# A change to a kernel

A Trainium2 kernel in raw Bass. Each change is traced through the code before it is run; then its result is given, and at the end why.

## The inputs

From the reference program:

~~~python
D_MODEL = 2048
BATCH = 1
SEQ = 256
DEPTH = 1
DEC_BATCH = 8
DEC_SEQ = 1
PAST_LEN = 2048
PAGE_SIZE = 128
N_META = 16
N_HEADS = 8
DK = D_MODEL // 16
DV = D_MODEL // N_HEADS
D_CONV = D_MODEL
CONV_W = 3
D_FF = 11 * D_MODEL // 4
CHUNK = 128
EPS = 1e-6
D_IN_PROJ = 4 * D_CONV + 2 * N_HEADS * DK + 3 * N_HEADS * DV + 2 * N_HEADS
kernel_name = 'hybrid_shortconv_mlstm_decoder_step'
_drawn_inputs = setup_inputs
def setup_inputs(seed: int = 0) -> dict:
    key = jax.random.key(seed)
    ks = jax.random.split(key, 20)
    def nrm(k, shape, scale):
        return jax.random.normal(k, shape, jnp.float32) * scale
    return {
        'x_prompt': nrm(ks[0], (BATCH, SEQ, D_MODEL), 1.0),
        'x_sample': nrm(ks[1], (DEC_BATCH, DEC_SEQ, D_MODEL), 1.0),
        'state_mlstm_C': nrm(ks[2], (DEPTH, DEC_BATCH, N_HEADS, DK, DV), DK ** -0.5),
        'state_mlstm_n': nrm(ks[3], (DEPTH, DEC_BATCH, N_HEADS, DK), DK ** -0.5),
        'state_mlstm_m': nrm(ks[4], (DEPTH, DEC_BATCH, N_HEADS), 1.0),
        'state_shortconv': nrm(ks[5], (DEPTH, DEC_BATCH, CONV_W - 1, D_CONV), 0.5),
        'state_ffnconv': nrm(ks[6], (DEPTH, DEC_BATCH, CONV_W - 1, 2 * D_FF), 0.5),
        'meta_tokens': nrm(ks[7], (N_META, D_MODEL), 1.0),
        'norm1_g': 1.0 + nrm(ks[8], (DEPTH, D_MODEL), 0.02),
        'w_in': nrm(ks[9], (DEPTH, D_MODEL, D_IN_PROJ), D_MODEL ** -0.5),
        'b_if': jnp.concatenate([nrm(ks[10], (DEPTH, N_HEADS), 0.1),
                                 3.0 + nrm(ks[11], (DEPTH, N_HEADS), 0.5)], axis=-1),
        'w_shortconv': nrm(ks[12], (DEPTH, CONV_W, D_CONV), CONV_W ** -0.5),
        'w_out': nrm(ks[13], (DEPTH, D_MODEL, D_MODEL), D_MODEL ** -0.5),
        'norm2_g': 1.0 + nrm(ks[14], (DEPTH, D_MODEL), 0.02),
        'w_up': nrm(ks[15], (DEPTH, D_MODEL, 2 * D_FF), D_MODEL ** -0.5),
        'w_ffconv': nrm(ks[16], (DEPTH, CONV_W, 2 * D_FF), CONV_W ** -0.5),
        'w_down': nrm(ks[17], (DEPTH, D_FF, D_MODEL), D_FF ** -0.5),
        'norm_f_g': 1.0 + nrm(ks[18], (D_MODEL,), 0.02),
    }
def setup_inputs(seed=0):
    import zlib
    import numpy as np
    out = dict(_drawn_inputs(seed))
    spreads = {}
    factors = {'norm2_g': 2.904, 'norm_f_g': 2.826}
    for name, (base, spread) in spreads.items():
        noise = np.random.default_rng([zlib.crc32(name.encode()), seed]).standard_normal(out[name].shape)
        drawn = base * np.exp(spread * noise) if base else spread * noise
        out[name] = __import__('jax').numpy.asarray(drawn.astype(out[name].dtype))
    for name, factor in factors.items():
        out[name] = (out[name] * factor).astype(out[name].dtype)
    return out
~~~

## The kernel

This version passes the check below. Parts that the changes do not touch are left out, as marked.

~~~python
import numpy as np
import concourse.bass as bass
from concourse import mybir
from contextlib import ExitStack
def hybrid_decoder_step(nc, ins, outs, scratch_rows, scratch_v, scratch_q):
    f32, f32r = mybir.dt.float32, mybir.dt.float32r
    ALU, ACT = mybir.AluOpType, mybir.ActivationFunctionType
    (x_prompt, x_sample, state_C, state_n, state_m, state_sconv, state_fconv, meta, norm1_g,
     w_in, b_if, w_sconv, w_out, norm2_g, w_up, w_fconv, w_down, norm_f_g) = ins
    (y_prompt, y_sample, p_C, p_n, p_m, p_sconv, p_fconv,
     s_C, s_n, s_m, s_sconv, s_fconv) = outs
    P = 128
    D = w_in.shape[1]
    NMETA = meta.shape[0]
    SEQ = x_prompt.shape[1]
    NS = x_sample.shape[0]
    H = state_C.shape[2]
    DK, DV = state_C.shape[3], state_C.shape[4]
    DFF = w_down.shape[1]
    EPS = 1e-6
    KSCALE = DK ** -0.5
    KT = D // P
    FT = DFF // P
    TP = NMETA + SEQ
    NT = TP + NS
    CW = w_sconv.shape[1]
    C0 = NMETA - 2 * (CW - 1)
    M0 = NMETA - (CW - 1)
    NCU = NT - C0
    NM = NT - M0
    PM = TP - M0
    NF = NT - NMETA
    MW = (NM + 3) // 4 * 4
    T2 = TP - 2 * P
    TL = NT - 2 * P
    NLAST = CW - 1 + NS
    OU, OC, OB = 0, D, 2 * D
    OQ = 3 * D
    OK = OQ + H * DK
    OV = OK + H * DK
    OO = OV + H * DV
    OIF = OO + H * DV
    OGA = OIF + 2 * H
    OGB = OGA + D
    GS = P // NS
    JG = DK // GS
    QC = DV + 8
    PB = 6 * KT + CW * 2 * FT + 8
    KU = 8
    RING = 4
    HST = 5
    PST = 6
    CH = 2
    FC = FT // CH
    DOWN_UNITS = ((0, 8), (8, 8), (16, FC - 16))
    HEAD_U = 32
    U_B = H * HEAD_U
    U_C = U_B + 2 * KT
    U_CH = 4 * FC + 3 * KT
    S_B = U_B // 2
    S_C = S_B + KT
    S_CH = 2 * FC + KT
    U_END = U_C + CH * U_CH
    R_EM, R_ES, R_DEC, R_W, RW = PM, 2 * PM, 2 * PM + NS, 2 * PM + 2 * NS, 2 * PM + 3 * NS
# ... lines 65 to 67 left out
    WG = W2 + T2
    WN = WG + 3
    Q2P, Q3P, Q4P = 32, 64, 96
    TK = Q3P + T2
    GF = 32
    Q = 32
    NQ = P // Q
    FR = NS * (CW - 1) * 2 * FT
    WR = CW * 2 * FT
    whole = WR // Q * Q
    FB = (2 * FT + Q - 1) // Q
    LAST = 16 * (4 * NQ + 2)
    GR = GF + H
    GL = 2 * GF
    GM = GL + GR
    ctx = ExitStack()
    with ctx:
        def sb(name, shape, dt=f32):
            return ctx.enter_context(nc.sbuf_tensor(name, shape, dt))
        def sem(name):
            return ctx.enter_context(nc.semaphore(name))
        xres = sb("xres", [P, KT, NT])
# ... lines 90 to 94 left out
        ident = sb("ident", [P, P])
        ones = sb("ones", [P, P])
# ... lines 97 to 107 left out
        acc = sb("acc", [P, NM])
# ... lines 109 to 113 left out
        REGION = (nc.sbuf_usable_end - base - 64) // 32 * 32
        sb("region", [P, REGION // 4])
        cursor = [0]
        def at(name, shape, dt=f32):
            size = int(np.prod(shape[1:])) * 4
            size = (size + 31) // 32 * 32
            t = nc.alloc_sbuf_tensor_at(name, shape, dt, offset=base + cursor[0])
            cursor[0] += size
            assert cursor[0] <= REGION, (name, cursor[0])
            return t
        HEAD = (2 * KT * MW * 4 - 2 * KT * NM * 4 + 511) // 512 * 512 + 2 * KT * NM * 4
# ... lines 125 to 223 left out
        sqs = at("sqs", [P, NM])
        cursor_co = cursor[0]
        co = at("co", [P, NLAST, Q])
        cursor[0] = cursor_co + NLAST * FB * Q * 4
        rm2 = at("rm2", [P, NM])
        rt2 = at("rt2", [P, NM])
        zs = at("zs", [P, 2, NM])
        cz = at("cz", [P, 2, NF])
        sg = at("sg", [P, NF])
        gg = at("gg", [P, NF])
        hid = at("hid", [P, NF])
        x3 = at("x3", [P, 2, NF])
        xg3 = at("xg3", [P, 2, 2 * P])
        rfs = at("rfs", [P, 9])
        each = at("each", [NS, P])
        rs = at("rs", [P, 1])
        rf, rfm, rfr = rfs[:, 0:3], rfs[:, 3:6], rfs[:, 6:9]
        cursor[0] += (448 - cursor[0]) % 512
        hh_b = cursor[0]
        fx = at("fx", [P, FR // Q, Q])
        fct = at("fct", [P, NS, CW - 1, 2 * FT])
        tmp_f = at("tmp_f", [P, 2 * FT, NS])
        wfx = at("wfx", [P, WR // Q + 1, Q])
        hh_end = cursor[0]
        cursor[0] = 0
        hl = at("hl", [P, FC, NF], f32r)
        cursor[0] = hh_b
# ... lines 251 to 258 left out
        bank = [ctx.enter_context(nc.psum_tensor(f"strip{i}", [P, 512], f32)) for i in range(RING)]
        aux = [ctx.enter_context(nc.psum_tensor(f"aux{i}", [P, 512], f32)) for i in range(4)]
# ... lines 261 to 296 left out
        h_step, hs_step, n_step = sem("h_step"), sem("hs_step"), sem("n_step")
        dec_done, kv_ready, c_updated, sacc_step = sem("dec_done"), sem("kv_ready"), sem("c_updated"), sem("sacc_step")
        cu_done, conv_step, a_done, ag_done, p_gate, b_done, mixed, mix_split = (
            sem("cu_done"), sem("conv_step"), sem("a_done"), sem("ag_done"), sem("p_gate"),
            sem("b_done"), sem("mixed"), sem("mix_split"))
        sig_a, sig_o, sig_b = sem("sig_a"), sem("sig_o"), sem("sig_b")
        sq_done, acc_done, x2g_step, acc_clear = (
            sem("sq_done"), sem("acc_done"), sem("x2g_step"), sem("acc_clear"))
        last_turned, r2_spread, r2_step, r2_root = (
            sem("last_turned"), sem("r2_spread"), sem("r2_step"), sem("r2_root"))
        fconv_step, sig_f, gg_done, hid_done, hid_split = (
            sem("fconv_step"), sem("sig_f"), sem("gg_done"), sem("hid_done"), sem("hid_split"))
        each_done, s_turned, x3_step, y_turned, y_copied, ssqf_done, rf_step, rf_root, y_done, y1_done = (
            sem("each_done"), sem("s_turned"), sem("x3_step"), sem("y_turned"), sem("y_copied"), sem("ssqf_done"), sem("rf_step"),
            sem("rf_root"), sem("y_done"), sem("y1_done"))
        up_turned, pads_clear = sem("up_turned"), sem("pads_clear")
        last_stored, up_stored, moved, stored = sem("last_stored"), sem("up_stored"), sem("moved"), sem("stored")
        x_bank = (bank[2], bank[3], aux[2], aux[3], aux[0], aux[1])
        block = ctx.enter_context(nc.Block())
        def used(u):
            return u + 1 + RING
        def out_of(s):
            return s + 1 + RING
        def col(c, j):
            return vecs[:, bass.ds(c * KT + j, 1)]
        @block.sync
        def _(sp):
            x_t = [(0, NMETA, P, x_prompt[0, 0:P - NMETA, :]),
                   (1, 0, P, x_prompt[0, P - NMETA:2 * P - NMETA, :]),
                   (2, 0, T2, x_prompt[0, 2 * P - NMETA:SEQ, :])]
            sp.sem_inc(lo_done, RING)
            def load_x(q):
                for j, a, b, src in x_t:
                    c = slice(q * D // 4, (q + 1) * D // 4)
                    sp.dma_start(x_tok[a:b, j, c], src[:, c]).then_inc(x_in[q], 16)
            def load(u, slot, src, kk):
                sp.wait_ge(lo_done, u + 1)
                sp.dma_start(w_raw[:, slot, 0:kk * P].rearrange("p (k n) -> p k n", k=kk),
                             src).then_inc(unit_landed[slot], 16)
# ... lines 336 to 339 left out
            def load_strip(u, i, view, c):
                for h in range(2):
                    load(u + h, (i + h) % RING, view[:, h * KU:(h + 1) * KU, bass.ds(c, P)], KU)
            def front(n):
                for s, c in enumerate((OQ + n * DK, OK + n * DK, OV + n * DV, OV + n * DV + P)):
                    load_strip(n * HEAD_U + 2 * s, 2 * s, w_in_v, c)
            def first_front():
                def first_unit(s, h, c):
                    load(2 * s + h, 2 * s + h, w_in_v[:, h * KU:(h + 1) * KU, c:c + P], KU)
                def third_unit(slot, c, h, done, value):
                    sp.wait_ge(done, value)
                    sp.dma_start(w_raw[:, slot, :].rearrange("p (k n) -> p k n", k=KU),
                                 w_in_v[:, h * KU:(h + 1) * KU, c:c + P]).then_inc(unit_landed[slot], 16)
# ... lines 353 to 378 left out
            def back(n):
                for jj in range(2):
                    for s, o in enumerate((OU, OC, OB, OGA, OO, OGB)):
                        load_strip(n * HEAD_U + 8 + 12 * jj + 2 * s, 2 * s, w_in_v, n * DV + o + jj * P)
# ... lines 383 to 403 left out
            for i, c in enumerate((slice(0, P), slice(P, D // 2), slice(D // 2, D))):
                sp.wait_ge(y_done, i + 1)
                sp.dma_start(y_prompt[0, 0:P, c], yt[:, 0, c]).then_inc(stored, 16)
            sp.wait_ge(y_done, 4)
            sp.dma_start(y_sample[:, 0, :].rearrange("b (m c) -> m b c", c=P), ys[:, :]).then_inc(stored, 16)
        @block.gpsimd
        def _(g):
            g.memset(ident[:, :], 0.0).then_inc(const_done, 1)
            g.memset(ones[:, :], 1.0).then_inc(const_done, 1)
            g.wait_ge(const_done, 2)
            g.affine_select(out=ident[:, :], in_=ident[:, :], compare_op=ALU.not_equal, fill=1.0,
                            base=0, pattern=[[-1, P]], channel_multiplier=1).then_inc(const_done, 1)
            g.memset(acc[:, :], 0.0).then_inc(const_done, 1)
            g.memset(msq[:, :], 1.0).then_inc(msq_clear, 1)
            g.memset(b_row[:, :], 0.0).then_inc(const_done, 1)
# ... lines 419 to 463 left out
            def spread(lo, n):
                return vecs[:, lo:lo + n].unsqueeze(2).broadcast_to([P, n, NS])
# ... lines 466 to 470 left out
            def conv_state():
                g.wait_ge(f_ready, 3)
                fcv = fct[:, :, :, :].rearrange("p b t f -> p t f b")
                g.tensor_tensor(pre_f[:, :, :], fcv[:, 0], spread(6 * KT, 2 * FT), ALU.mult).then_inc(pre_step, 1)
                g.wait_ge(pre_step, 3)
                g.tensor_tensor(tmp_f[:, :, :], fcv[:, 1], spread(6 * KT + 2 * FT, 2 * FT), ALU.mult)\
                 .then_inc(pre_step, 1)
                g.wait_ge(pre_step, 5)
                g.tensor_tensor(pre_f[:, :, :], pre_f[:, :, :], tmp_f[:, :, :], ALU.add).then_inc(pre_step, 1)
            dec = rb[:, R_DEC:R_DEC + NS]
            def back(n, first=False):
                s0 = n * 16
                j0 = n * 2
# ... lines 484 to 489 left out
                g.tensor_tensor(wsc[:, :], rb[:, R_W:R_W + NS], scale_t[:, :], ALU.mult).then_inc(wsc_done, 1)
                g.tensor_tensor(qkd[:, :, 2], dec, ones[:, 0:NS], ALU.mult).then_inc(qkd_done, 1)
                g.wait_ge(evacuated, out_of(s0 + 1))
                g.tensor_tensor(qkd[:, :, 0], q_t[:, PM:NM], ones[:, 0:NS], ALU.mult).then_inc(qkd_done, 1)
                g.wait_ge(wsc_done, n + 1)
                g.tensor_tensor(qkd[:, :, 1], tails[:, T2:T2 + NS], wsc[:, :], ALU.mult).then_inc(qkd_done, 1)
# ... lines 496 to 506 left out
                for jj in range(2):
# ... lines 508 to 513 left out
                    if jj == 0:
                        ps = n * PST
                        g.wait_ge(p_done, n + 1)
                        g.tensor_tensor(wx[:, Q1:PM], pt[:, Q1:PM], pt[:, W1:W2], ALU.add).then_inc(psum_step, 1)
                        g.tensor_tensor(wx[:, 0:Q1], pt[:, 0:Q1], ones[:, 0:Q1], ALU.mult).then_inc(psum_step, 1)
                        g.tensor_tensor(wx[:, PM:NM], q_t[:, PM:NM], sn[:, :], ALU.mult).then_inc(psum_step, 1)
                        g.wait_ge(psum_step, ps + 1)
                        g.tensor_tensor(wx[:, Q2:PM], wx[:, Q2:PM], pt[:, W2:WG], ALU.add).then_inc(psum_step, 1)
                        g.wait_ge(psum_step, ps + 4)
                        g.tensor_tensor(p_hi[:, :], wx[:, 0:NM], ones[:, 0:1].broadcast_to([P, NM]), ALU.mult).then_inc(psum_step, 1)
                        g.wait_ge(psum_step, ps + 5)
                        g.tensor_tensor(p_lo[:, :], wx[:, 0:NM], p_hi[:, :].bitcast(f32), ALU.subtract).then_inc(psum_step, 1)
                        g.wait_ge(vb_in, n * 32 + 32)
                        for jp in range(JG // 2):
# ... lines 528 to 531 left out
                            g.tensor_tensor(kv[:, :, :], vg[:, :].unsqueeze(1).broadcast_to([P, 2, DV]),
                                            kw_p.unsqueeze(2).broadcast_to([P, 2, DV]), ALU.mult).then_inc(kv_ready, 1)
                            g.wait_ge(kv_ready, n * (JG // 2) + (jp + 1))
                            if jp == 0:
# ... lines 536 to 558 left out
            def store_last(q):
                p0 = q * Q
                c = slice(p0, p0 + Q)
                g.dma_start(p_sconv[0, 0].rearrange("t (j q c) -> q j t c", q=NQ, c=Q)[q],
                            co[p0:p0 + KT, 0:CW - 1, :]).then_inc(last_stored, 16)
                g.dma_start(s_sconv[0, :, CW - 2, :].rearrange("b (j q c) -> q j b c", q=NQ, c=Q)[q],
                            co[p0:p0 + KT, CW - 1:, :]).then_inc(last_stored, 16)
                g.dma_start(s_n[0, :, :, c].rearrange("b h c -> h b c"),
                            co[p0 + KT:p0 + KT + H, CW - 1:, :]).then_inc(last_stored, 16)
                g.dma_start(p_n[0, 0, :, c], co[p0 + KT:p0 + KT + H, 0, :]).then_inc(last_stored, 16)
# ... lines 569 to 571 left out
            for m in range(KT):
                g.wait_ge(sq_done, m + 2)
                g.wait_ge(acc_done, m + 1)
                g.tensor_tensor(acc[:, :], acc[:, :], sqs[:, :], ALU.add).then_inc(acc_done, 1)
                if m == 0:
                    g.wait_ge(mix_split, 2 * KT)
# ... lines 578 to 582 left out
                    g.dma_start(wfx[p, WR // Q, :], wf_r[WR - Q:WR, p]).then_inc(fconv_in, 16)
                if m == 9:
                    conv_state()
                if m == 10:
                    g.wait_ge(last_turned, 1)
                    mr = slice(KT + H, KT + H + 1)
                    g.dma_start(s_m[0], co[mr, CW - 1:, 0:H]).then_inc(last_stored, 16)
                    g.dma_start(p_m[0], co[mr, 0, 0:H]).then_inc(last_stored, 16)
                if m in range(11, 11 + NQ):
                    store_last(m - 11)
            g.wait_ge(r2_spread, 1)
            g.memset(acc[:, :], 0.0).then_inc(acc_clear, 1)
            g.memset(rfm[:, :], 1.0).then_inc(acc_clear, 1)
            g.tensor_tensor(each[:, :].rearrange("p (m b) -> p m b", b=NS), ident[0:NS, 0:NS].unsqueeze(1).broadcast_to([NS, KT, NS]),
                            ones[0:NS, :].rearrange("p (m b) -> p m b", b=NS), ALU.mult).then_inc(each_done, 1)
            with g.Fori(0, FT) as f:
                g.wait_ge(sig_f, f + 1)
                g.tensor_tensor(gg[:, :], sg[:, :], cz[:, 0, :], ALU.mult).then_inc(gg_done, 1)
                g.wait_ge(fconv_step, f * 10 + 10)
                g.wait_ge(gg_done, f + 1)
                g.tensor_tensor(hid[:, :], gg[:, :], cz[:, 1, :], ALU.mult).then_inc(hid_done, 1)
            def store_up(q, e):
                p0 = q * Q
                w = min(Q, 2 * FT - e * Q)
                f = slice(e * Q, e * Q + w)
                g.dma_start(p_fconv[0, 0].rearrange("t (f q c) -> q f t c", q=NQ, c=Q)[q, f],
                            uo[p0:p0 + w, 0:CW - 1, e, :]).then_inc(up_stored, 16)
                g.dma_start(s_fconv[0, :, CW - 2, :].rearrange("b (f q c) -> q f b c", q=NQ, c=Q)[q, f],
                            uo[p0:p0 + w, CW - 1:, e, :]).then_inc(up_stored, 16)
            g.wait_ge(acc_clear, 1)
            for m in range(KT, 2 * KT - 1):
                g.wait_ge(sq_done, m + 2)
                g.wait_ge(acc_done, m + 1)
                g.tensor_tensor(acc[:, 0:NF], acc[:, 0:NF], sqs[:, 0:NF], ALU.add).then_inc(acc_done, 1)
                if m == KT:
                    g.wait_ge(up_turned, 1)
# ... lines 619 to 621 left out
        def _(act):
            def split_hi(u, slot, n16):
                act.wait_ge(unit_landed[slot], n16)
                act.wait_ge(unit_used, u + 1)
                act.activation(w_hi[:, slot, :], w_raw[:, slot, :], ACT.Copy).then_inc(hi_done, 1)
            def step(n, per, base_u, i):
                u4 = n * per + (base_u + i + RING)
                split_hi(u4, i % RING, n * (16 * per // RING) + 16 * ((base_u + i) // RING + 2))
            act.dma_start(var_rows[0:KT, :], norm1_g[0].rearrange("(j p) -> j p", p=P)).then_inc(norm_in, 16)
            act.dma_start(x_tok[0:NMETA, 0, :], meta).then_inc(ends_in, 16)
            act.dma_start(x_tok[T2:TL, 2, :], x_sample[:, 0, :]).then_inc(ends_in, 16)
            act.wait_ge(norm_turned, 1)
            act.activation(vecs[:, 0:KT], aux[0][:, 0:KT], ACT.Copy).then_inc(copied, 1)
            act.wait_ge(copied, 1)
            for k in range(KT):
# ... lines 637 to 643 left out
                for kept in (k - 2, k) if k % 4 == 3 else ():
                    act.wait_ge(xl_done, kept + 1)
                    act.activation(xres[:, kept, :], x_bank[kept % 6][:, 0:NT], ACT.Copy).then_inc(x_copied, 1)
                if k == 7:
                    act.wait_ge(hi_done, 2)
                    split_hi(1, 1, 16)
            act.wait_ge(hi_done, 4)
            def squares(j):
                r = P if j < 2 else TL
                if j > 0:
                    act.wait_ge(ssq_done, j)
                act.activation(sq_junk[0:r, :], x_tok[0:r, j, :], ACT.Square, accum_out=ssq[0:r, j:j + 1])\
                 .then_inc(ssq_done, 1)
            act.wait_ge(const_done, 5)
            act.activation(scale_t[:, :], ones[:, 0:NS], ACT.Copy, scale=KSCALE).then_inc(scale_done, 1)
            act.wait_ge(ends_in, 16 * 2)
            for q in range(4):
# ... lines 661 to 664 left out
            s_C_v = s_C[0].rearrange("b h (g j) v -> h g b (j v)", j=JG)
            def front(n, first=False):
                for i in range(8):
                    step(n, HEAD_U, 0, i)
                    if first and i == 0:
                        act.wait_ge(ms_done, 2)
                        act.activation(rms[:, :], msq[:, :], ACT.Sqrt).then_inc(rms_done, 1)
                    if first and i == 2:
                        act.wait_ge(params_turned, 1)
# ... lines 674 to 699 left out
            def store_v(n):
                act.wait_ge(vs_done, n * 2 + 1)
                act.dma_start(scratch_v[bass.ds(n, 1), :].rearrange("a (b v) -> (a b) v", b=NS), v24[T2:T2 + NS, :])\
                   .then_inc(vs_stored, 16)
            def store_q(n):
                act.wait_ge(vs_done, n * 2 + 2)
                act.dma_start(scratch_q_w[n], qkd24[:, :].rearrange("r (g j) -> r g j", j=JG))\
                   .then_inc(vs_stored, 16)
            def sample_values():
                act.activation(v24[:, 0:P], aux[3][Q2P:Q2P + T2 + NS, 0:P], ACT.Copy)
                act.activation(v24[:, P:DV], aux[3][Q3P:Q3P + T2 + NS, 0:P], ACT.Copy).then_inc(vs_done, 1)
            def token_values():
                act.activation(v_hi[:, 0:2, 0:DV], aux[1][:, :].rearrange("p (j v) -> p j v", j=2), ACT.Copy)
                act.activation(v_1[:, :], aux[1][:, DV:2 * DV], ACT.Copy).then_inc(v_kept, 1)
            def last_values():
                for w, q0 in enumerate((Q2P, Q3P)):
                    for p0 in (Q2P, Q3P):
                        act.activation(v_hi[p0:p0 + T2, 2, w * P:(w + 1) * P], aux[3][q0:q0 + T2, 0:P], ACT.Copy)
            def back(n, first=False, last=False):
                j0 = n * 2
                s0 = n * 16
# ... lines 721 to 798 left out
            back(H - 1, last=True)
            def square_into(m, src):
                act.wait_ge(acc_done, m + 1)
                act.activation(sqs[:, 0:src.shape[1]], src, ACT.Square).then_inc(sq_done, 1)
            act.sem_inc(sq_done, 1)
            with act.Fori(0, KT // 4) as n:
# ... lines 805 to 809 left out
            act.wait_ge(r2_step, 1)
            act.activation(rt2[:, :], rm2[:, :], ACT.Sqrt).then_inc(r2_root, 1)
            for c in range(CH):
                u0 = U_C + c * U_CH
                with act.Fori(0, FC // 2) as n:
                    for p in range(2):
                        step(n, 8, u0, 4 * p)
                        step(n, 8, u0, 4 * p + 1)
                        step(n, 8, u0, 4 * p + 2)
                        act.wait_ge(fconv_step, n * 20 + (10 * c * FC + 10 * p + 5))
                        act.activation(sg[:, :], cz[:, 0, :], ACT.Sigmoid).then_inc(sig_f, 1)
                        step(n, 8, u0, 4 * p + 3)
                u1 = u0 + 4 * FC
                if c == 0:
                    with act.Fori(0, KT // 4) as n:
                        for i in range(12):
                            step(n, 12, u1, i)
            for m in range(KT):
                for i in range(3):
                    if u1 + 3 * m + i + RING < U_END:
                        step(0, 12, u1, 3 * m + i)
                act.wait_ge(x3_step, 2 * m + 1)
                square_into(KT + m, x3[:, m % 2, :])
                if m % 4 == 0 and m > 0:
                    gq = m // 4 - 1
                    act.wait_ge(y_turned, 4 * (gq + 1))
                    for t in range(2):
                        act.activation(yt[:, t, 512 * gq:512 * gq + 512], aux[t][:, :], ACT.Copy)\
                         .then_inc(y_copied, 1)
            act.wait_ge(rf_step, 3)
            act.activation(rfr[:, :], rfm[:, :], ACT.Sqrt).then_inc(rf_root, 1)
            act.wait_ge(rf_step, 7)
            act.wait_ge(y_copied, 2 * (KT // 4 - 1))
            act.activation(yt[:, 1, 0:D // 2], yt[:, 1, 0:D // 2], ACT.Copy, scale=rf[:, 1:2]).then_inc(y1_done, 1)
            act.wait_ge(y1_done, 1)
            act.dma_start(y_prompt[0, P:2 * P, 0:D // 2], yt[:, 1, 0:D // 2]).then_inc(stored, 16)
            act.activation(yt[:, 1, D // 2:D * 3 // 4], yt[:, 1, D // 2:D * 3 // 4], ACT.Copy, scale=rf[:, 1:2])
            act.wait_ge(y_turned, KT)
            act.activation(yt[:, 1, D * 3 // 4:D], aux[1][:, :], ACT.Copy, scale=rf[:, 1:2]).then_inc(y1_done, 1)
            act.wait_ge(y1_done, 2)
            act.dma_start(y_prompt[0, P:2 * P, D // 2:D], yt[:, 1, D // 2:D]).then_inc(stored, 16)
            act.wait_ge(pc_stored, 16 * H)
            act.wait_ge(c_stored, 16 * H)
            act.wait_ge(moved, 16 * 2)
# ... lines 854 to 857 left out
        def _(v):
            def split_lo(u, slot):
                v.wait_ge(hi_done, u + 1)
                v.tensor_tensor(w_lo[:, slot, :], w_raw[:, slot, :], w_hi[:, slot, :].bitcast(f32),
                                ALU.subtract).then_inc(lo_done, 1)
            def step(n, per, base_u, i):
                split_lo(n * per + (base_u + i + RING), i % RING)
            def take(u, b, out, c0, width, from_c=C0):
                v.wait_ge(unit_used, used(u))
                v.tensor_tensor(out, bank[b][:, c0 - from_c:c0 - from_c + width], rbc[:, c0:c0 + width], ALU.mult).then_inc(evacuated, 1)
            def take_kv(u, b, out, tail):
                v.wait_ge(unit_used, used(u))
                v.tensor_tensor(out, bank[b][:, 0:2 * P], rbc[:, 0:2 * P], ALU.mult)
                v.tensor_tensor(tails[:, tail:tail + NT - 2 * P], bank[b][:, 2 * P:NT], rbc[:, 2 * P:NT], ALU.mult)\
                 .then_inc(evacuated, 1)
            def refine(r, c, root, mean, out, done, d0):
                v.reciprocal(out[0:r, c], root[0:r, c]).then_inc(done, 1)
                v.wait_ge(done, d0 + 1)
                v.tensor_tensor(root[0:r, c], out[0:r, c], out[0:r, c], ALU.mult).then_inc(done, 1)
                v.wait_ge(done, d0 + 2)
                v.scalar_tensor_tensor(out=root[0:r, c], in0=root[0:r, c], scalar=-0.5, in1=mean[0:r, c],
                                       op0=ALU.mult, op1=ALU.mult).then_inc(done, 1)
                v.wait_ge(done, d0 + 3)
                v.scalar_tensor_tensor(out=out[0:r, c], in0=root[0:r, c], scalar=1.5, in1=out[0:r, c],
                                       op0=ALU.add, op1=ALU.mult).then_inc(done, 1)
            v.sem_inc(evacuated, RING)
            v.wait_ge(pads_clear, 3)
            v.wait_ge(const_done, 3)
            v.tensor_reduce(sel[:, :], ident[:, :].rearrange("p (g b) -> p b g", b=NS), mybir.AxisListType.X, ALU.add)\
             .then_inc(sel_done, 1)
            for k in range(KT):
# ... lines 889 to 892 left out
                if k % 2 == 1:
                    v.tensor_copy(xres[:, k - 1, :], x_bank[(k - 1) % 6][:, 0:NT]).then_inc(x_kept, 1)
                if k == 3:
                    v.wait_ge(half_hi, 1)
# ... lines 897 to 899 left out
                if k in (3, 11):
# ... lines 901 to 904 left out
                    v.tensor_scalar(w_hi[:, u, :], w_raw[:, u, :], 1.0, None, ALU.mult).then_inc(hi_done, 1)
            v.wait_ge(lo_done, RING + 4)
            v.wait_ge(ssq_done, 3)
            v.wait_ge(msq_clear, 1)
            v.tensor_scalar(msq[:, 0:2], ssq[:, 0:2], 1.0 / D, EPS, ALU.mult, ALU.add).then_inc(ms_done, 1)
            v.tensor_scalar(msq[0:TL, 2:3], ssq[0:TL, 2:3], 1.0 / D, EPS, ALU.mult, ALU.add).then_inc(ms_done, 1)
            def norm_rows():
                v.wait_ge(rms_done, 1)
                refine(P, slice(0, 3), rms, msq, rtok, rtok_done, 0)
                v.wait_ge(rtok_done, 4)
                for j in range(3):
                    r = P if j < 2 else TL
                    v.tensor_scalar(diag[0:r, j, :], ident[0:r, :], rtok[0:r, j:j + 1], None, ALU.mult)\
                     .then_inc(diag_done, 1)
            def front(n, first=False):
                u0 = n * HEAD_U
                s0 = n * 16
# ... lines 922 to 1107 left out
            def tile_of(t, m, a, b):
                return t[:, bass.ds(m, 1), a:b].rearrange("p a t -> p (a t)")
# ... lines 1110 to 1116 left out
            def out_four(n):
                for q in range(4):
                    m = n * 4 + q
                    step(n, 8, U_B, 2 * q)
                    v.wait_ge(unit_used, used(n * 8 + (U_B + 2 * q + 1)))
                    v.wait_ge(sq_done, m + 1)
                    v.wait_ge(x2g_step, m * 2 + 1)
                    v.tensor_tensor(x2s[:, :], bank[q][:, 0:NM], tile_of(xres, m, M0, NT), ALU.add)\
# ... lines 1125 to 1145 left out
            v.wait_ge(r2_spread, 1)
            v.tensor_scalar(rm2[:, :], aux[0][:, 0:NM], 1.0 / D, EPS, ALU.mult, ALU.add).then_inc(r2_step, 1)
            v.wait_ge(r2_root, 1)
            refine(P, slice(0, NM), rt2, rm2, rbc, r2_step, 1)
            v.wait_ge(r2_step, 5)
            for c in range(CH):
                u0 = U_C + c * U_CH
                s0 = S_C + c * S_CH
                with v.Fori(0, FC // 2) as n:
                    for p in range(2):
# ... lines 1156 to 1182 left out
                        fl = n * 2 + p
                        v.tensor_scalar(tile_of(hh, fl, 0, NF), hid[:, :], 1.0, None, ALU.mult).then_inc(hid_split, 1)
                        v.wait_ge(hid_split, f * 2 + 1)
                        v.tensor_tensor(tile_of(hl, fl, 0, NF), hid[:, :], tile_of(hh, fl, 0, NF).bitcast(f32),
# ... lines 1187 to 1199 left out
            v.wait_ge(evacuated, out_of(s1 - 1))
            v.wait_ge(last_stored, LAST)
            v.wait_ge(fconv_step, 10 * FT)
            v.transpose(uo[:, :, :, :].rearrange("p t e c -> p (t e c)"), up_last[:, :, :].rearrange("p t f -> p (t f)"))\
             .then_inc(up_turned, 1)
            for m in range(KT):
                for i in range(3):
                    if u1 + 3 * m + i + RING < U_END:
                        step(0, 12, u1, 3 * m + i)
                v.wait_ge(unit_used, used(u1 + 3 * m + 2))
                if m >= 2:
                    v.wait_ge(sq_done, KT + m)
                v.tensor_tensor(x3[:, m % 2, :], bank[m % RING][:, 0:NF], xres[:, m, NMETA:NT], ALU.add)\
                 .then_inc(x3_step, 1)
                v.wait_ge(x3_step, 2 * m + 1)
                if m >= 2:
                    v.wait_ge(y_turned, m - 1)
                g_m = vecs[:, 2 * KT + m:2 * KT + m + 1]
                v.tensor_scalar(xs[:, m, :], x3[:, m % 2, 2 * P:NF], g_m, None, ALU.mult)
                v.tensor_scalar(xg3[:, m % 2, :], x3[:, m % 2, 0:2 * P], g_m, None, ALU.mult).then_inc(x3_step, 1)
            v.wait_ge(ssqf_done, 1)
            v.wait_ge(acc_clear, 2)
            for j, b in enumerate((aux[3], bank[0], bank[1])):
                r = P if j < 2 else NS
                v.tensor_scalar(rfm[0:r, j:j + 1], b[0:r, 0:1], 1.0 / D, EPS, ALU.mult, ALU.add).then_inc(rf_step, 1)
            v.wait_ge(rf_root, 1)
            refine(P, slice(0, 3), rfr, rfm, rf, rf_step, 3)
            v.wait_ge(rf_step, 7)
            v.wait_ge(y_copied, 2 * (KT // 4 - 1))
            q = D // 4
            for c in (slice(0, P), slice(P, D // 2)):
                v.tensor_scalar(yt[:, 0, c], yt[:, 0, c], rf[:, 0:1], None, ALU.mult).then_inc(y_done, 1)
            v.tensor_scalar(yt[:, 0, D // 2:3 * q], yt[:, 0, D // 2:3 * q], rf[:, 0:1], None, ALU.mult)
            v.wait_ge(y_turned, KT)
            v.tensor_scalar(yt[:, 0, 3 * q:D], aux[0][:, :], rf[:, 0:1], None, ALU.mult).then_inc(y_done, 1)
            v.wait_ge(s_turned, 2)
            v.tensor_copy(rs[:, :], aux[3][:, 1:2]).then_inc(rf_step, 1)
            v.wait_ge(rf_step, 8)
            v.tensor_scalar(ys[:, :], aux[2][:, 0:P], rs[:, :], None, ALU.mult).then_inc(y_done, 1)
        @block.tensor
        def _(pe):
            def turn(out, in_, k):
                return pe.transpose(out, in_, ident[0:k, 0:k])
            pe.sem_inc(unit_used, RING)
            pe.wait_ge(const_done, 3)
            pe.wait_ge(const_done, 4)
            def warm(count):
                for _ in range(count):
                    pe.matmul(aux[1][:, 0:NM], ones[:, :], acc[:, :], start=True, stop=True)
            warm(5)
# ... lines 1250 to 1259 left out
                def part(k, j):
                    n = P if j < 2 else TL
                    return turn(x_bank[k % 6][:, j * P:j * P + n], x_tok[0:n, j, k * P:(k + 1) * P], n)
# ... lines 1263 to 1276 left out
            def first_hi(s, lo, hi):
# ... lines 1278 to 1288 left out
                return mm
            def first_lo_part(s, lo, hi, last=False):
                c0 = C0 if s == 0 else 0
                h = lo // KU
                if h == 0:
                    pe.wait_ge(first_lo, s + 1)
                else:
                    pe.wait_ge(lo_done, RING + 2 * (s + 1))
                for k in range(lo, hi):
                    pe.wait_ge(xh_done, k + 1)
                    mm = pe.matmul(bank[s][:, 0:NT - c0], w_lo[:, 2 * s + h, (k - h * KU) * P:(k - h * KU + 1) * P],
                                   xh[:, k, c0:NT], start=False, stop=(last and k == KT - 1))
                return mm
            def gates(lo, hi):
                for k in range(lo, hi):
                    for t, xt in enumerate((xh, xl)):
                        mm = pe.matmul(aux[1][0:GM, 0:NT], gws[:, k, :], xt[:, k, :], start=(k == 0 and t == 0),
                                       stop=(k == KT - 1 and t == 1))
                return mm
# ... lines 1308 to 1324 left out
            first_hi(0, 12, 16)
            first_lo_part(0, 12, 16, True).then_inc(unit_used, 2)
            first_hi(1, 12, 16)
            first_lo_part(1, 8, 16, True).then_inc(unit_used, 1)
            pe.wait_ge(x_kept, KT // 2)
            pe.wait_ge(x_copied, KT // 2)
# ... lines 1331 to 1340 left out
            turn(aux[2][:, 2 * P:2 * P + NS * H], n_rows[:, :], NS * H).then_inc(f_turned, 1)
            def unit(u, slot, b, k0, kk, rh, rl, c0, c1, first, last, waits=(), frees=1):
                pe.wait_ge(hi_done, u + 1)
                for k in range(kk):
# ... lines 1345 to 1348 left out
                    for t, xt in enumerate((rh, rl)):
                        pe.matmul(bank[b][:, 0:c1 - c0], w_hi[:, slot, w], xt[:, k0 + k, c0:c1],
                                  start=(first and k == 0 and t == 0), stop=False)
                pe.wait_ge(lo_done, u + 1 + RING)
                for k in range(kk):
                    w = slice(k * P, (k + 1) * P)
                    mm = pe.matmul(bank[b][:, 0:c1 - c0], w_lo[:, slot, w], rh[:, k0 + k, c0:c1],
                                   start=False, stop=(last and k == kk - 1))
                if frees:
                    mm.then_inc(unit_used, frees)
            def strip(s, u, i, b, rh, rl, c0, c1, need=(), between=None):
                for h in range(2):
                    if h == 1 and between is not None:
                        between()
                    waits = [(k - h * KU, sm, x) for k, sm, x in need if k // KU == h]
                    if h == 1:
                        waits.append((2, evacuated, s + 2))
                    unit(u + h, (i + h) % RING, b, h * KU, KU, rh, rl, c0, c1, h == 0, h == 1, waits)
            def tiles_ready(done, per, start, n):
                return [(0, done, start + per * (n // 2)), (n // 2, done, start + per * (n - 2)),
                        (n - 2, done, start + per * (n - 1)), (n - 1, done, start + per * n)]
            def mix_strip(n, s, c0, c1, between=None):
                strip(n * 16 + s, n * HEAD_U + 2 * s, 2 * s, s % RING, xh, xl, c0, c1, (), between)
            def spread_r():
                pe.wait_ge(diag_done, 3)
                for j in range(3):
                    r = P if j < 2 else TL
                    mm = pe.matmul(aux[3][:, j * P:j * P + r], ones[0:r, :], diag[0:r, j, 0:r], start=True, stop=True)
                mm.then_inc(r_spread, 1)
            def front(n, first=False):
                for s in range(4):
                    if first and s < 2:
                        continue
                    mix_strip(n, s, C0 if s == 0 else 0, NT, spread_r if first and s == 2 else None)
                    if first and s == 3:
                        pe.wait_ge(r_done, 1)
                        pe.wait_ge(s_step, 3)
                        for j in range(3):
                            r = P if j < 2 else T2
                            mm = turn(aux[1][0:r, j * H:(j + 1) * H], a_row[:, j * P:j * P + r], H)
                        mm.then_inc(a_turned, 1)
            def back(n):
                for s in range(4, 16):
                    mix_strip(n, s, C0, NT)
                    if s == 4:
                        pe.wait_ge(evacuated, out_of(n * 16 + 3))
                        for c0, k0, nr, q0, nq in ((0, 0, P, 0, PM), (W1, P, P, Q1, PM - Q1), (W2, 2 * P, T2, Q2, T2)):
                            keys = k_t[:, k0:k0 + nr] if k0 < 2 * P else tails[:, 0:T2]
                            mm = pe.matmul(aux[0][0:nr, c0:c0 + nq], keys, q_t[:, q0:q0 + nq],
                                           start=True, stop=True)
                        mm.then_inc(scores_done, 1)
                        for t in range(2):
                            for w in range(2):
# ... lines 1402 to 1412 left out
                    if s == 10:
# ... lines 1414 to 1429 left out
                        mm = pe.matmul(state, k_hi[0:TK, 2, :], v_hi[0:TK, 2, :], start=False, stop=True)
                        mm.then_inc(cn_done, 1)
                        pe.wait_ge(sel_done, 1)
                        pe.wait_ge(sacc_step, (n + 1) * (JG + 1))
                        for w in range(2):
                            mm = pe.matmul(aux[0][:, PM + w * NS:PM + (w + 1) * NS], sacc[:, 0, w * P:(w + 1) * P],
                                           sel[:, :], start=True, stop=True)
                        mm.then_inc(sample_done, 1)
                        pe.wait_ge(psum_step, n * PST + PST)
                        pe.matmul(aux[2][:, 0:NM], ones[:, :].bitcast(f32r), p_hi[:, :], start=True, stop=False)
# ... lines 1440 to 1448 left out
            def out_strip(i, q, need=()):
                strip(i * 4 + (S_B + q), i * 8 + (U_B + 2 * q), 2 * q, q, mh, ml, 0, NM, need)
            def out_unit(q, h, waits, frees):
                unit(U_B + 2 * q + h, 2 * q + h, q, h * KU, KU, mh, ml, 0, NM, h == 0, h == 1, waits, frees)
# ... lines 1453 to 1461 left out
            def up_strip(c, i, q, need=(), between=None):
                strip(i * 4 + (S_C + c * S_CH + q), i * 8 + (U_C + c * U_CH + 2 * q), 2 * q, q, xh, xl, 0, NM, need, between)
            def down_strip(c, i, q, need=(), bank_free=None):
                u = i * 12 + (U_C + c * U_CH + 4 * FC + 3 * q)
                for h, (k, kk) in enumerate(DOWN_UNITS):
                    waits = [(x - k, sm, value) for x, sm, value in need if k <= x < k + kk]
                    if h == 2 and bank_free is not None:
                        waits.append((2,) + bank_free)
                    unit(u + h, (3 * q + h) % RING, q, k, kk, hh, hl, 0, NF, h == 0, h == len(DOWN_UNITS) - 1, waits)
            for c in range(CH):
                if c == 0:
                    def spread_r2():
                        pe.wait_ge(acc_done, KT + 1)
                        pe.matmul(aux[0][:, 0:NM], ones[:, :], acc[:, :], start=True, stop=True).then_inc(r2_spread, 1)
                    up_strip(0, 0, 0, tiles_ready(x2g_step, 2, 1, KT), spread_r2)
                    for q in range(1, 4):
# ... lines 1478 to 1489 left out
            def turn_y(m):
                pe.wait_ge(x3_step, 2 * m + 2)
                if m % 4 == 0:
                    pe.wait_ge(y_copied, 2 * (m // 4))
                o = (m % 4) * P
                turn(aux[0][:, o:o + P], xg3[:, m % 2, 0:P], P)
                turn(aux[1][:, o:o + P], xg3[:, m % 2, P:2 * P], P).then_inc(y_turned, 1)
            for m in range(KT):
                free = (evacuated, s1 + m + 2) if m < RING - 1 else (x3_step, 2 * (m + 1 - RING) + 1)
                down_strip(1, m // 4, m % 4, hid_need if m == 0 else (), free)
                if m > 0:
                    turn_y(m - 1)
            def sums(squares, first, last):
                for j, b in enumerate((aux[3], bank[0], bank[1])):
                    r = P if j < 2 else NS
                    mm = pe.matmul(b[0:r, 0:1], squares[:, j * P:j * P + r], ones[:, 0:1], start=first, stop=last)
                return mm
            pe.wait_ge(acc_done, 2 * KT)
            sums(acc, True, False)
            pe.wait_ge(sq_done, 2 * KT + 1)
            sums(sqs, False, True).then_inc(ssqf_done, 1)
            turn_y(KT - 1)
            turn(aux[2][:, 0:P], xs[:, :, :].rearrange("p m b -> p (m b)"), P).then_inc(s_turned, 1)
            pe.wait_ge(each_done, 1)
            pe.wait_ge(rf_step, 7)
            pe.matmul(aux[3][:, 1:2], each[:, :], rf[0:NS, 2:3], start=True, stop=True).then_inc(s_turned, 1)
_INS = ['x_prompt', 'x_sample', 'state_mlstm_C', 'state_mlstm_n', 'state_mlstm_m', 'state_shortconv',
        'state_ffnconv', 'meta_tokens', 'norm1_g', 'w_in', 'b_if', 'w_shortconv', 'w_out', 'norm2_g',
        'w_up', 'w_ffconv', 'w_down', 'norm_f_g']
def out_shapes(a):
    depth, nb, heads, dk, dv = a['state_mlstm_C'].shape
    b, seq, d = a['x_prompt'].shape
    rows, ff2 = a['state_ffnconv'].shape[2:]
    return [(b, seq, d), a['x_sample'].shape, (depth, b, heads, dk, dv), (depth, b, heads, dk), (depth, b, heads),
            (depth, b, rows, d), (depth, b, rows, ff2), (depth, nb, heads, dk, dv), (depth, nb, heads, dk),
            (depth, nb, heads), (depth, nb, rows, d), (depth, nb, rows, ff2)]
def kernel(**inputs):
    import concourse.bacc as _bacc
# ... lines 1528 to 1532 left out
    ins = [nc.dram_tensor(f"in_{n}", arrays[n].shape, f32, kind="ExternalInput").ap() for n in _INS]
    outs = [nc.dram_tensor(f"out_{i}", s, f32, kind="ExternalOutput").ap() for i, s in enumerate(out_shapes(arrays))]
    nb, heads, _, dv = arrays['state_mlstm_C'].shape[1:]
    seq_w = arrays['x_prompt'].shape[1] + arrays['w_shortconv'].shape[1] - 1
    rows = nc.dram_tensor("scratch_rows", (heads, 2 * seq_w + 3 * nb), f32, kind="Internal").ap()
    vrows = nc.dram_tensor("scratch_v", (heads, nb * dv), f32, kind="Internal").ap()
    qrows = nc.dram_tensor("scratch_q", (heads, nb * 3 * arrays['state_mlstm_C'].shape[3]), f32, kind="Internal").ap()
# ... lines 1540 to 1543 left out
~~~

## The check

Each version is built for the chip and then run in the instruction-level simulator with its race detector on. The run must end, and the outputs must be finite and agree with the reference within bounds. A version can fail by a data race, a semaphore race, a deadlock, NaN or inf, wrong values, a read of memory that it has not written, or a refusal by the build. The simulator fills memory that was never written with NaN and refuses most reads of bytes that still belong to an earlier tile.

## Change 1, to the kernel above

~~~diff
--- before.py
+++ after.py
@@ -235,7 +235,8 @@
         x3 = at("x3", [P, 2, NF])
         xg3 = at("xg3", [P, 2, 2 * P])
         rfs = at("rfs", [P, 9])
-        each = at("each", [NS, P])
+        root_in = at("root_in", [P, 1])
+        each = at("each", [P, P])
         rs = at("rs", [P, 1])
         rf, rfm, rfr = rfs[:, 0:3], rfs[:, 3:6], rfs[:, 6:9]
         cursor[0] += (448 - cursor[0]) % 512
@@ -306,11 +307,13 @@
             sem("last_turned"), sem("r2_spread"), sem("r2_step"), sem("r2_root"))
         fconv_step, sig_f, gg_done, hid_done, hid_split = (
             sem("fconv_step"), sem("sig_f"), sem("gg_done"), sem("hid_done"), sem("hid_split"))
-        each_done, s_turned, x3_step, y_turned, y_copied, ssqf_done, rf_step, rf_root, y_done, y1_done = (
+        each_done, s_turned, x3_step, y_turned, y_copied, ssqf_done, rf_step, y_done, y1_done = (
             sem("each_done"), sem("s_turned"), sem("x3_step"), sem("y_turned"), sem("y_copied"), sem("ssqf_done"), sem("rf_step"),
-            sem("rf_root"), sem("y_done"), sem("y1_done"))
+            sem("y_done"), sem("y1_done"))
         up_turned, pads_clear = sem("up_turned"), sem("pads_clear")
         last_stored, up_stored, moved, stored = sem("last_stored"), sem("up_stored"), sem("moved"), sem("stored")
+        rf_root = sem("rf_root")
+        x3_half, sq_half = sem("x3_half"), sem("sq_half")
         x_bank = (bank[2], bank[3], aux[2], aux[3], aux[0], aux[1])
         block = ctx.enter_context(nc.Block())
         def used(u):
@@ -592,9 +595,9 @@
                     store_last(m - 11)
             g.wait_ge(r2_spread, 1)
             g.memset(acc[:, :], 0.0).then_inc(acc_clear, 1)
-            g.memset(rfm[:, :], 1.0).then_inc(acc_clear, 1)
-            g.tensor_tensor(each[:, :].rearrange("p (m b) -> p m b", b=NS), ident[0:NS, 0:NS].unsqueeze(1).broadcast_to([NS, KT, NS]),
-                            ones[0:NS, :].rearrange("p (m b) -> p m b", b=NS), ALU.mult).then_inc(each_done, 1)
+            g.memset(root_in[:, :], 1.0).then_inc(acc_clear, 1)
+            g.tensor_tensor(each[:, :].rearrange("p (m b) -> p m b", b=NS), ident[:, P - NS:P].unsqueeze(1).broadcast_to([P, KT, NS]),
+                            ones[:, :].rearrange("p (m b) -> p m b", b=NS), ALU.mult).then_inc(each_done, 1)
             with g.Fori(0, FT) as f:
                 g.wait_ge(sig_f, f + 1)
                 g.tensor_tensor(gg[:, :], sg[:, :], cz[:, 0, :], ALU.mult).then_inc(gg_done, 1)
@@ -824,21 +827,31 @@
                     with act.Fori(0, KT // 4) as n:
                         for i in range(12):
                             step(n, 12, u1, i)
+            act.wait_ge(acc_clear, 2)
+            act.activation(rfr[:, 0:1], root_in[:, :], ACT.Sqrt).then_inc(rf_root, 1)
             for m in range(KT):
                 for i in range(3):
                     if u1 + 3 * m + i + RING < U_END:
                         step(0, 12, u1, 3 * m + i)
-                act.wait_ge(x3_step, 2 * m + 1)
-                square_into(KT + m, x3[:, m % 2, :])
+                if m == KT - 1:
+                    act.wait_ge(rf_root, 1)
+                    act.wait_ge(acc_done, 2 * KT)
+                    act.wait_ge(x3_half, 1)
+                    act.activation(sqs[:, 0:P], x3[:, m % 2, 0:P], ACT.Square).then_inc(sq_half, 1)
+                    act.wait_ge(x3_step, 2 * m + 1)
+                    act.activation(sqs[:, P:NF], x3[:, m % 2, P:NF], ACT.Square).then_inc(sq_done, 1)
+                else:
+                    act.wait_ge(x3_step, 2 * m + 1)
+                    square_into(KT + m, x3[:, m % 2, :])
                 if m % 4 == 0 and m > 0:
                     gq = m // 4 - 1
                     act.wait_ge(y_turned, 4 * (gq + 1))
                     for t in range(2):
                         act.activation(yt[:, t, 512 * gq:512 * gq + 512], aux[t][:, :], ACT.Copy)\
                          .then_inc(y_copied, 1)
-            act.wait_ge(rf_step, 3)
+            act.wait_ge(rf_step, 1)
             act.activation(rfr[:, :], rfm[:, :], ACT.Sqrt).then_inc(rf_root, 1)
-            act.wait_ge(rf_step, 7)
+            act.wait_ge(rf_step, 5)
             act.wait_ge(y_copied, 2 * (KT // 4 - 1))
             act.activation(yt[:, 1, 0:D // 2], yt[:, 1, 0:D // 2], ACT.Copy, scale=rf[:, 1:2]).then_inc(y1_done, 1)
             act.wait_ge(y1_done, 1)
@@ -872,6 +885,8 @@
                  .then_inc(evacuated, 1)
             def refine(r, c, root, mean, out, done, d0):
                 v.reciprocal(out[0:r, c], root[0:r, c]).then_inc(done, 1)
+                newton(r, c, root, mean, out, done, d0)
+            def newton(r, c, root, mean, out, done, d0):
                 v.wait_ge(done, d0 + 1)
                 v.tensor_tensor(root[0:r, c], out[0:r, c], out[0:r, c], ALU.mult).then_inc(done, 1)
                 v.wait_ge(done, d0 + 2)
@@ -1209,8 +1224,15 @@
                 v.wait_ge(unit_used, used(u1 + 3 * m + 2))
                 if m >= 2:
                     v.wait_ge(sq_done, KT + m)
-                v.tensor_tensor(x3[:, m % 2, :], bank[m % RING][:, 0:NF], xres[:, m, NMETA:NT], ALU.add)\
-                 .then_inc(x3_step, 1)
+                if m == KT - 1:
+                    v.tensor_tensor(x3[:, m % 2, 0:P], bank[m % RING][:, 0:P], xres[:, m, NMETA:NMETA + P], ALU.add)\
+                     .then_inc(x3_half, 1)
+                    v.wait_ge(x3_half, 1)
+                    v.tensor_tensor(x3[:, m % 2, P:NF], bank[m % RING][:, P:NF], xres[:, m, NMETA + P:NT], ALU.add)\
+                     .then_inc(x3_step, 1)
+                else:
+                    v.tensor_tensor(x3[:, m % 2, :], bank[m % RING][:, 0:NF], xres[:, m, NMETA:NT], ALU.add)\
+                     .then_inc(x3_step, 1)
                 v.wait_ge(x3_step, 2 * m + 1)
                 if m >= 2:
                     v.wait_ge(y_turned, m - 1)
@@ -1218,13 +1240,11 @@
                 v.tensor_scalar(xs[:, m, :], x3[:, m % 2, 2 * P:NF], g_m, None, ALU.mult)
                 v.tensor_scalar(xg3[:, m % 2, :], x3[:, m % 2, 0:2 * P], g_m, None, ALU.mult).then_inc(x3_step, 1)
             v.wait_ge(ssqf_done, 1)
-            v.wait_ge(acc_clear, 2)
-            for j, b in enumerate((aux[3], bank[0], bank[1])):
-                r = P if j < 2 else NS
-                v.tensor_scalar(rfm[0:r, j:j + 1], b[0:r, 0:1], 1.0 / D, EPS, ALU.mult, ALU.add).then_inc(rf_step, 1)
-            v.wait_ge(rf_root, 1)
-            refine(P, slice(0, 3), rfr, rfm, rf, rf_step, 3)
-            v.wait_ge(rf_step, 7)
+            v.tensor_scalar(rfm[:, :], aux[3][:, 0:3], 1.0 / D, EPS, ALU.mult, ALU.add).then_inc(rf_step, 1)
+            v.wait_ge(rf_step, 1)
+            v.wait_ge(rf_root, 2)
+            refine(P, slice(0, 3), rfr, rfm, rf, rf_step, 1)
+            v.wait_ge(rf_step, 5)
             v.wait_ge(y_copied, 2 * (KT // 4 - 1))
             q = D // 4
             for c in (slice(0, P), slice(P, D // 2)):
@@ -1233,8 +1253,8 @@
             v.wait_ge(y_turned, KT)
             v.tensor_scalar(yt[:, 0, 3 * q:D], aux[0][:, :], rf[:, 0:1], None, ALU.mult).then_inc(y_done, 1)
             v.wait_ge(s_turned, 2)
-            v.tensor_copy(rs[:, :], aux[3][:, 1:2]).then_inc(rf_step, 1)
-            v.wait_ge(rf_step, 8)
+            v.tensor_copy(rs[:, :], aux[3][:, 4:5]).then_inc(rf_step, 1)
+            v.wait_ge(rf_step, 6)
             v.tensor_scalar(ys[:, :], aux[2][:, 0:P], rs[:, :], None, ALU.mult).then_inc(y_done, 1)
         @block.tensor
         def _(pe):
@@ -1499,20 +1519,23 @@
                 down_strip(1, m // 4, m % 4, hid_need if m == 0 else (), free)
                 if m > 0:
                     turn_y(m - 1)
-            def sums(squares, first, last):
-                for j, b in enumerate((aux[3], bank[0], bank[1])):
-                    r = P if j < 2 else NS
-                    mm = pe.matmul(b[0:r, 0:1], squares[:, j * P:j * P + r], ones[:, 0:1], start=first, stop=last)
-                return mm
+            def sums(squares, j, first, last):
+                t0 = j * P if j < 2 else NF - P
+                return pe.matmul(aux[3][:, j:j + 1], squares[:, t0:t0 + P], ones[:, 0:1], start=first, stop=last,
+                                 skip_group_check=True)
             pe.wait_ge(acc_done, 2 * KT)
-            sums(acc, True, False)
+            for j in range(3):
+                sums(acc, j, j == 0, False)
+            pe.wait_ge(sq_half, 1)
+            sums(sqs, 0, False, False)
             pe.wait_ge(sq_done, 2 * KT + 1)
-            sums(sqs, False, True).then_inc(ssqf_done, 1)
+            sums(sqs, 1, False, False)
+            sums(sqs, 2, False, True).then_inc(ssqf_done, 1)
             turn_y(KT - 1)
             turn(aux[2][:, 0:P], xs[:, :, :].rearrange("p m b -> p (m b)"), P).then_inc(s_turned, 1)
             pe.wait_ge(each_done, 1)
-            pe.wait_ge(rf_step, 7)
-            pe.matmul(aux[3][:, 1:2], each[:, :], rf[0:NS, 2:3], start=True, stop=True).then_inc(s_turned, 1)
+            pe.wait_ge(rf_step, 5)
+            pe.matmul(aux[3][:, 4:5], each[:, :], rf[:, 2:3], start=True, stop=True).then_inc(s_turned, 1)
 _INS = ['x_prompt', 'x_sample', 'state_mlstm_C', 'state_mlstm_n', 'state_mlstm_m', 'state_shortconv',
         'state_ffnconv', 'meta_tokens', 'norm1_g', 'w_in', 'b_if', 'w_shortconv', 'w_out', 'norm2_g',
         'w_up', 'w_ffconv', 'w_down', 'norm_f_g']
~~~

### Trace

1. Hunks in order.
 - Region layout: new `root_in [P,1]` after `rfs`; `each` goes from `[NS,P]` to `[P,P]`.
 - Semaphores: `rf_root` declared elsewhere; `x3_half` and `sq_half` added.
 - Pool: the memset moves from `rfm` to `root_in`; `each` is built from `ident[:, P-NS:P]` on 128 partitions.
 - Activation: early Sqrt into `rfr[:, 0:1]`; the last square is split at column P; `rf_step` waits 3 and 7 become 1 and 5.
 - Vector: `refine` is split into `refine` and `newton`; the last `x3` add is split; one `rfm` instruction reads `aux[3][:, 0:3]`; `rs` reads `aux[3][:, 4:5]`; waits are renumbered.
 - Tensor: `sums` targets columns 0 to 2 of `aux[3]` instead of three banks; the final matmul goes to column 4.

2. Constants: NT=280, M0=14, NM=266, NF=264, KT=16, NS=8, P=128. Space: from `sqs` to `rs` the old bytes are 1088+3840+1088+1088+2144+2112+3·1056+2112+2048+64+512+32 = 19296, which is 352 mod 512. `each` costs 512 bytes per partition in both shapes, because only `shape[1:]` counts. `root_in` costs 32. The next line pads the cursor to 448 mod 512, so `hh_b` is unchanged unless the old pad was below 32, in which case it rises by 512. The start of `sqs` is set in lines left out, so the total cannot be formed. In the usual case the padding absorbs the 32 bytes.

3. Do the new bytes collide with an earlier tenant of the region? `each` now writes partitions 8 to 127 as well. The Pool engine does so after `g.wait_ge(r2_spread, 1)`. The old code memset all 128 partitions of `rfm`, a few bytes below, at the same point. The tenants' layout is left out, so no failure can be shown, and the printed wait puts the write behind the norm-2 sum.

4. Third token chunk: `t0 = NF - P` = 136, so columns 136..263 land in rows 0..127 of column 2. Samples are columns 256..263, hence rows 120..127. Does `each` select those? `ident[:, 120:128]` has its one for sample b in row 120+b, repeated over 16 m. `each.T @ rf[:, 2:3]` therefore gives row m·8+b the value `rf[120+b, 2]`, matching `xs` flattened as `(m b)`. The broadcast shape [128,16,8] fits 128 columns. Rows 0..119 hold finite roots of real tokens, so the zeros contribute no NaN. The indices agree.

5. PSUM groups in one bank. Order: acc j=0 with start, acc j=1 and j=2 without, sqs 0, sqs 1, sqs 2 with stop. Does a start clear another column's partial sum? Only the first matmul has start=True. The Trainium skill's PSUM page says such a matmul clears the bits of the whole bank on the quadrants written, and that a matmul without it overwrites where the bit is clear and adds where set. M is 128, so all four quadrants are cleared; columns 1 and 2 overwrite on acc and add on sqs. This is the page's first idiom, with disjoint columns. The later `aux[3][:, 4:5]` start clears bits but not data, and follows `rf_step` 5, after the read of columns 0:3. `skip_group_check=True` concerns the group check; the skill does not say how it acts, and no printed line contradicts it.

6. Written rows: `aux[3][:, 0:3]` is filled on 128 partitions because each squares slice has 128 columns. `rfm[:, :]` is therefore written completely, and the removed memset and `v.wait_ge(acc_clear, 2)` guarded only rows that were unwritten before. `rfr` is written whole by the final Sqrt, and `root_in` has its memset before `act.wait_ge(acc_clear, 2)` releases the read.

7. `rf_step`: rfm 1, reciprocal 2, then `newton` with d0=1 waits 2, 3, 4 and makes 3, 4, 5; `rs` makes 6. Waits: activation 1 and 5, vector 1, 5 and 6, tensor 5. All meet the intended increment. `newton` is defined in the same function before any call of `refine`, and `norm_rows` (d0=0) and the `r2_step` use (d0=1) keep their counts. Hidden lines are unchanged; a waiter there on the old numbers cannot be seen.

8. `rf_root`: early Sqrt gives 1, final gives 2. Could the vector wait pass early? It asks for 2, and both increments come from one engine in order, with `act.wait_ge(rf_root, 1)` between the two writes of `rfr[:, 0:1]`. `acc_clear` still gets two increments from Pool: the accumulator's memset first, then `root_in`'s.

9. Split x3 at m=15: slot 1, bank 3. First add writes columns 0..127 from `xres` columns 16..143, second columns 128..263 from 144..279; source and destination widths are 128 and 136. Before the write, `v.wait_ge(sq_done, 31)`: `sq_done` begins at 1 and the square of m=13 is index 29, which brings it to 31, so slot 1's square is finished. `x3_half` is waited for before the second add, and `x3_step` then reaches 31, so the `tensor_scalar` reads of the full slot are ordered. Tensor writes nothing more into bank 3 after strip 15, so two vector reads meet no collision.

10. Split square: is `sqs` still being read by Pool? Pool's second loop runs m=16..30; the last add brings `acc_done` to 32, and `act.wait_ge(acc_done, 2 * KT)` asks for 32. Activation writes 0:128 and signals `sq_half`; tensor then reads only 0:128 while activation writes 128:264, which is disjoint. The second square gives `sq_done` 33, which is `2 * KT + 1`; tensor's chunks 1 and 2 read 128..255 and 136..263 after it. Chunks 1 and 2 overlap as sources only.

11. Circular waits at the end. Tensor finishes strip 15 and `turn_y(14)`, then waits for `acc_done` 32, which needs `sq_done` 32 from m=14. `sq_half` needs `x3_half`, which needs strip 15's `unit_used` and `sq_done` 31, both already produced. `y_turned` 14 is met by `turn_y(13)`, so the vector engine reaches `x3_step` 32 before it waits for `ssqf_done`. `turn_y(15)` needs 32, and `y_copied` 6 comes from activation at m=12. The early wait on `acc_clear` precedes the down loop, and Pool raised it before its FT loop. There is no cycle.

12. Bank use after `ssqf_done`: vector reads `aux[3]` while tensor writes aux[0], aux[1] and aux[2], other banks. The matmul into `aux[3]` waits for `rf_step` 5, and `rs` reads column 4 after `s_turned` 2. The early Sqrt and the split Square change only values already ordered. Operands are legal: Pool touches SBUF only, and tensor writes PSUM only.

13. No fault found. The riskiest new access is the shared accumulation in `aux[3]`, closed by `sums(acc, j, j == 0, False)`, which starts only once. What remains open is the hidden region layout under the wider `each` and the unseen base of `sqs`. The forecast is that the version passes.

Verdict before the run: it passes the check (chance of passing: 84 in 100).

### Result

The version passed the check. It also gave the right result on a Trainium2 chip.

## Why change 1 passed

A near version failed with a data race:

~~~text
PsumBankConflict: PSUM bank conflict (core 0): Activation READ(aux3) and the earlier DVE READ(aux3) both use PSUM bank 7, partitions 0-31, and nothing orders them: the earlier instruction is DVE instruction #1891 and engine Activation is only synchronized with DVE instructions through #1888.
[cut]
~~~

From that version to this one:

~~~diff
--- before.py
+++ after.py
@@ -236,5 +236,5 @@
         xg3 = at("xg3", [P, 2, 2 * P])
         rfs = at("rfs", [P, 9])
-        eps = at("eps", [P, 1])
+        root_in = at("root_in", [P, 1])
         each = at("each", [P, P])
         rs = at("rs", [P, 1])
@@ -596,5 +596,5 @@
             g.wait_ge(r2_spread, 1)
             g.memset(acc[:, :], 0.0).then_inc(acc_clear, 1)
-            g.memset(eps[:, :], EPS).then_inc(acc_clear, 1)
+            g.memset(root_in[:, :], 1.0).then_inc(acc_clear, 1)
             g.tensor_tensor(each[:, :].rearrange("p (m b) -> p m b", b=NS), ident[:, P - NS:P].unsqueeze(1).broadcast_to([P, KT, NS]),
                             ones[:, :].rearrange("p (m b) -> p m b", b=NS), ALU.mult).then_inc(each_done, 1)
@@ -829,5 +829,5 @@
                             step(n, 12, u1, i)
             act.wait_ge(acc_clear, 2)
-            act.activation(rfr[:, 0:1], eps[:, :], ACT.Sqrt).then_inc(rf_root, 1)
+            act.activation(rfr[:, 0:1], root_in[:, :], ACT.Sqrt).then_inc(rf_root, 1)
             for m in range(KT):
                 for i in range(3):
@@ -850,6 +850,6 @@
                         act.activation(yt[:, t, 512 * gq:512 * gq + 512], aux[t][:, :], ACT.Copy)\
                          .then_inc(y_copied, 1)
-            act.wait_ge(ssqf_done, 1)
-            act.activation(rfr[:, :], aux[3][:, 0:3], ACT.Sqrt, bias=eps[:, :], scale=1.0 / D).then_inc(rf_root, 1)
+            act.wait_ge(rf_step, 1)
+            act.activation(rfr[:, :], rfm[:, :], ACT.Sqrt).then_inc(rf_root, 1)
             act.wait_ge(rf_step, 5)
             act.wait_ge(y_copied, 2 * (KT // 4 - 1))
~~~

The sums of squares now share `aux[3]`, so the easiest break is two engines on that bank. The PSUM page gives the rule: two different engines may not touch one bank and 32-partition quadrant at once, read against read included.

In this version only the Vector engine reads `aux[3][:, 0:3]`, in `v.tensor_scalar(rfm[:, :], aux[3][:, 0:3], ...)`. It writes them, scaled by `1.0 / D` and with `EPS` added, to SBUF and raises `rf_step`. `act.wait_ge(rf_step, 1)` then releases `act.activation(rfr[:, :], rfm[:, :], ACT.Sqrt)`, which needs no PSUM. The later `aux[3][:, 4:5]` matmul waits for `rf_step` 5.

The near version had `act.wait_ge(ssqf_done, 1)` and took the Sqrt from `aux[3][:, 0:3]`. The Vector engine also starts its read at `ssqf_done`, so the two reads were unordered. The message names an Activation read and a DVE read of `aux3`, bank 7, partitions 0-31; they are likely these two lines. Page and message agree. The near version on a chip: not run.

The accumulation holds for another reason: only `sums(acc, j, j == 0, False)` starts, and the three groups use disjoint columns.

The trace in hindsight. The forecast was right. Steps 5, 7 and 12 decided it: one start in the bank, `rf_step` counted to 6, and the writes to `aux[3]` ordered around the Vector engine's reads. Step 12 did not set an Activation read against the Vector read of `aux[3]`, which is where the near version broke; step 7's Activation wait on `rf_step` 1 covers it only indirectly. Steps 2 and 3 rested on left-out layout lines, and step 5 left `skip_group_check=True` open; the pass settles those doubts for the check, and the chip run gave the right result.

To carry over. When sums that lay in separate PSUM banks are gathered into one, list every engine that touches that bank, readers included, and find the wait that orders each pair; two readers released by the same semaphore, such as `ssqf_done`, are not ordered with each other.
